# A change to a kernel

A Trainium2 kernel in Tile. Each change is traced through the code before it is run; then its result is given, and at the end why.

## The inputs

From the reference program:

~~~python
D_MODEL = 1024
BATCH = 1
SEQ = 512
DEPTH = 2
CHUNK = 64
N_META = 16
Q_BLOCK = 128
DIFF_HEADS = 4
DIFF_HEAD_DIM = 64
DIFF_V_DIM = 2 * DIFF_HEAD_DIM
FOX_HEADS = 8
FOX_HEAD_DIM = 64
DIFF_QK_W = DIFF_HEADS * 2 * DIFF_HEAD_DIM
DIFF_V_W = DIFF_HEADS * DIFF_V_DIM
FOX_W = FOX_HEADS * FOX_HEAD_DIM
EVEN_IN_W = 2 * DIFF_QK_W + DIFF_V_W + 3 * FOX_W + FOX_HEADS
EVEN_MIX_W = DIFF_V_W + FOX_W
RET_HEADS = 4
RET_QK_DIM = D_MODEL // RET_HEADS
RET_V_DIM = 2 * RET_QK_DIM
RET_QK_W = RET_HEADS * RET_QK_DIM
RET_V_W = RET_HEADS * RET_V_DIM
RET_IN_W = 2 * RET_QK_W + 2 * RET_V_W
D_FF = 4 * D_MODEL
N_EVEN = (DEPTH + 1) // 2
N_ODD = DEPTH // 2
DEEPNORM_ALPHA = (2 * DEPTH) ** 0.25
DEEPNORM_BETA = (8 * DEPTH) ** -0.25
LN_EPS = 1e-5
RMS_EPS = 1e-6
kernel_name = "hybrid_diff_fox_retention_deepnorm"
F32 = jnp.float32
_drawn_inputs = setup_inputs
def setup_inputs(seed: int = 0) -> dict:
    key = jax.random.key(seed)
    ks = jax.random.split(key, 13)
    def nrm(k, shape, scale):
        return jax.random.normal(k, shape, F32) * scale
    beta = DEEPNORM_BETA
    x = nrm(ks[0], (BATCH, SEQ, D_MODEL), 1.0)
    meta_tokens = nrm(ks[1], (N_META, D_MODEL), 1.0)
    even_col_scale = jnp.concatenate([
        jnp.ones((2 * DIFF_QK_W,), F32), jnp.full((DIFF_V_W,), beta, F32),
        jnp.ones((2 * FOX_W,), F32), jnp.full((FOX_W,), beta, F32),
        jnp.ones((FOX_HEADS,), F32)])
    even_w_in = nrm(ks[2], (N_EVEN, D_MODEL, EVEN_IN_W), D_MODEL ** -0.5) * even_col_scale
    even_f_bias = jnp.linspace(1.0, 6.0, FOX_HEADS, dtype=F32) + nrm(ks[3], (N_EVEN, FOX_HEADS), 0.1)
    diff_lambda = nrm(ks[4], (N_EVEN, 4, DIFF_HEAD_DIM), 0.1)
    diff_subln_g = 1.0 + nrm(ks[5], (N_EVEN, DIFF_V_DIM), 0.02)
    even_w_out = nrm(ks[6], (N_EVEN, EVEN_MIX_W, D_MODEL), EVEN_MIX_W ** -0.5 * beta)
    ret_col_scale = jnp.concatenate([
        jnp.ones((2 * RET_QK_W,), F32), jnp.full((RET_V_W,), beta, F32), jnp.ones((RET_V_W,), F32)])
    ret_w_in = nrm(ks[7], (N_ODD, D_MODEL, RET_IN_W), D_MODEL ** -0.5) * ret_col_scale
    ret_w_out = nrm(ks[8], (N_ODD, RET_V_W, D_MODEL), RET_V_W ** -0.5 * beta)
    ln_g = 1.0 + nrm(ks[9], (DEPTH, 2, D_MODEL), 0.02)
    ln_b = nrm(ks[10], (DEPTH, 2, D_MODEL), 0.02)
    ffn_w1 = nrm(ks[11], (DEPTH, D_MODEL, D_FF), D_MODEL ** -0.5 * beta)
    ffn_w2 = nrm(ks[12], (DEPTH, D_FF, D_MODEL), D_FF ** -0.5 * beta)
    return {"x": x, "meta_tokens": meta_tokens, "even_w_in": even_w_in, "even_f_bias": even_f_bias,
            "diff_lambda": diff_lambda, "diff_subln_g": diff_subln_g, "even_w_out": even_w_out,
            "ret_w_in": ret_w_in, "ret_w_out": ret_w_out, "ln_g": ln_g, "ln_b": ln_b,
            "ffn_w1": ffn_w1, "ffn_w2": ffn_w2}
def setup_inputs(seed=0):
    import zlib
    import numpy as np
    out = dict(_drawn_inputs(seed))
    spreads = {}
    factors = {'diff_lambda': 24.458, 'diff_subln_g': 8.0, 'even_f_bias': 3.433}
    for name, (base, spread) in spreads.items():
        noise = np.random.default_rng([zlib.crc32(name.encode()), seed]).standard_normal(out[name].shape)
        drawn = base * np.exp(spread * noise) if base else spread * noise
        out[name] = __import__('jax').numpy.asarray(drawn.astype(out[name].dtype))
    for name, factor in factors.items():
        out[name] = (out[name] * factor).astype(out[name].dtype)
    return out
~~~

## The kernel

This version passes the check below.

~~~python
import math
from contextlib import ExitStack
import concourse.bass as bass
import concourse.tile as tile
from concourse import mybir
from concourse._compat import with_exitstack
F32 = mybir.dt.float32
F32R = mybir.dt.float32r
AF = mybir.ActivationFunctionType
ALU = mybir.AluOpType
AX = mybir.AxisListType
P = 128
D = 1024
KT = D // P
SEQ = 512
META = 16
L = SEQ + META
HALF = L // 2
STACK = 6 * META
CHUNK = 64
DIFF_HEADS = 4
FOX_HEADS = 8
RET_HEADS = 4
DFF = 4096
NG = 4
ALPHA = math.sqrt(2.0)
LAM_INIT = 0.8 - 0.6 * math.exp(0.0)
LN_EPS = 1e-5
RMS_EPS = 1e-6
BIG = 1.0e30
SQ_SCALE = 2.0 ** -40
N_STAG = 6
N_PRE = 3
LAST_SPLIT = 256
AHEAD = 4
MEAN_AT, VAR_AT = 0, 2
GROUP = 2
RET_GROUP = 2
RET_VAR = 0
SQ_AT = 0
POWER_AT = 1
NORM_AT = 2
ON_ACT = 1
DLAG = 1
FLAG = 1
GATE = mybir.DependencyInfo(mybir.DependencyClass.NoSync, mybir.DependencyReason.SCHED_ONLY)
def weight_plan():
    plan = []
    qa, ka, va, qb, kb, vb = (512 * i for i in range(6))
    def wide(name, c0):
        for kk in range(4):
            plan.append(("B", name, 0, 256 * kk, c0))
    def tall(name, c0, r0=0):
        plan.append(("A", name, 0, r0, c0))
    wide("even_w_in", va)
    for p in range(8):
        q0, k0 = (qa + P * p, ka + P * p) if p < 4 else (qb + P * (p - 4), kb + P * (p - 4))
        if p == 4:
            wide("even_w_in", vb)
        tall("even_w_in", q0)
        tall("even_w_in", k0)
    for f in range(KT):
        tall("even_w_out", P * f)
    def mlp(layer):
        def up(g, f):
            plan.append(("A", "ffn_w1", layer, 0, D * g + P * f))
        def down(g, f):
            plan.append(("A", "ffn_w2", layer, D * g, P * f))
        for f in range(8):
            up(0, f)
        for g in range(NG):
            if g + 1 < NG:
                up(g + 1, 0)
                up(g + 1, 1)
            for f in range(KT):
                down(g, f)
            if g + 1 < NG:
                for f in range(2, 8):
                    up(g + 1, f)
    mlp(0)
    def ret_qk(h):
        for base in (0, 1024):
            for t in range(2):
                tall("ret_w_in", base + 256 * h + P * t)
    ret_qk(0)
    for h in range(RET_HEADS):
        wide("ret_w_in", 2048 + 512 * h)
        for t in range(4):
            tall("ret_w_in", 4096 + 512 * h + P * t)
        if h + 1 < RET_HEADS:
            ret_qk(h + 1)
        if h % 2:
            for c in range(4):
                for g in (h - 1, h):
                    plan.append(("C", "ret_w_out", 0, 512 * g, 256 * c))
    mlp(1)
    return plan
@with_exitstack
def kernel_body(
    ctx: ExitStack,
    tc: tile.TileContext,
    x: bass.AP,
    w: bass.AP,
    wfb: bass.AP,
    fbias: bass.AP,
    lamv: bass.AP,
    subln: bass.AP,
    lnp: bass.AP,
    c_nb: bass.AP,
    c_fm: bass.AP,
    c_rd: bass.AP,
    c_rm: bass.AP,
    c_id: bass.AP,
    c_mb: bass.AP,
    c_sel: bass.AP,
    c_e4: bass.AP,
    out: bass.AP,
):
    nc = tc.nc
    act, dve, pe = nc.scalar, nc.vector, nc.tensor
    plan = weight_plan()
    cpool = ctx.enter_context(tc.tile_pool(name="cpool", bufs=1))
    upool = ctx.enter_context(tc.tile_pool(name="upool", bufs=44))
    rpool = ctx.enter_context(tc.tile_pool(name="rpool", bufs=3))
    spool = ctx.enter_context(tc.tile_pool(name="spool", bufs=64))
    ps_mm = ctx.enter_context(tc.tile_pool(name="ps_mm", bufs=2, space=bass.MemoryType.PSUM))
    ps_s = ctx.enter_context(tc.tile_pool(name="ps_s", bufs=4, space=bass.MemoryType.PSUM))
    def both(dt=F32, name="u"):
        return upool.tile([P, 2, L], dt, tag="u", name=name)
    def two(dt=F32, name="u"):
        t = both(dt, name)
        return t[:, 0, :], t[:, 1, :]
    def flat(dt, name):
        return both(dt, name).rearrange("p a b -> p (a b)")[:, :1024]
    def bank(name="bank"):
        return ps_s.tile([P, 512], F32, tag="s", name=name)
    def two_banks(name="mm"):
        return ps_mm.tile([P, 2, 512], F32, tag="mm", name=name)
    def small(shape, name="sm"):
        return spool.tile(shape, F32, tag="sm", name=name)
    def f(t):
        return t.bitcast(F32)
    def dup(t, n):
        return t.rearrange("p (o n) -> p o n", o=1).broadcast_to([P, 2, n])
    def use_log_exp(after=None):
        if after is None:
            act.preload_act_table_set("natural_log_exp_and_others")
        else:
            with tc.issue_after(after.ins):
                act.preload_act_table_set("natural_log_exp_and_others")
    queue = {"next": 0, "used": 0, "ready": [], "open": None}
    marks = {}
    def prepare():
        i = queue["next"]
        if i == len(plan):
            return
        queue["next"] += 1
        raw = rpool.tile([P, 1024], F32, tag="raw", name="raw")
        load = nc.sync.dma_start(out=raw, in_=w[i])
        if i - AHEAD in marks:
            tc.add_manual_dep(load.ins, marks[i - AHEAD], GATE, reason="weights on time")
        wh, wl = flat(F32R, "wh"), flat(F32R, "wl")
        act.copy(out=wh, in_=raw)
        dve.tensor_tensor(out=wl, in0=raw, in1=f(wh), op=ALU.subtract)
        queue["ready"].append((wh, wl))
    def weights(kind, ahead=2):
        while queue["next"] < min(len(plan), queue["used"] + 1 + ahead):
            prepare()
        assert plan[queue["used"]][0] == kind
        queue["open"] = queue["used"]
        queue["used"] += 1
        wh, wl = queue["ready"].pop(0)
        k, n = {"A": (8, P), "B": (2, 512), "C": (4, 256)}[kind]
        return tuple(t.rearrange("p (k n) -> p k n", k=k, n=n) for t in (wh, wl))
    PASSES = ((0, 0), (0, 1), (1, 0))
    def product(outs, pairs, lo=0, hi=None):
        hi = len(pairs) if hi is None else hi
        for k in range(lo, hi):
            lhs, rhs = pairs[k]
            for i, (a, b) in enumerate(PASSES):
                for dst, sel in outs:
                    mm = pe.matmul(dst, lhsT=lhs[a], rhs=sel(rhs[b]), start=k == 0 and i == 0,
                                   stop=k == len(pairs) - 1 and i == 2)
                    if queue["open"] is not None:
                        marks[queue["open"]] = mm.ins.name
                        queue["open"] = None
    def cols(c0, n):
        return lambda t: t[:, c0:c0 + n]
    def stationary(wt, k):
        return [wt[0][:, k, :], wt[1][:, k, :]]
    def dense_parts(wt, xs, span):
        c0, n = span
        pairs = [[stationary(wt, k), xs[k]] for k in range(len(xs))]
        if n == L:
            ps = two_banks()
            outs = [(ps[:, 0, :HALF], cols(0, HALF)), (ps[:, 1, :HALF], cols(HALF, HALF))]
            return ps[:, :, :HALF], outs, pairs
        ps = bank()
        return ps[:, :n], [(ps[:, :n], cols(c0, n))], pairs
    def dense(wt, xs, span):
        ps, outs, pairs = dense_parts(wt, xs, span)
        product(outs, pairs)
        return ps
    def dense_steps(wt, xs, span, size, done):
        ps, outs, pairs = dense_parts(wt, xs, span)
        for lo in range(0, len(pairs), size):
            product(outs, pairs, lo, lo + size)
            if lo + size < len(pairs):
                yield
        done(ps)
    def run_all(steps):
        for _ in steps:
            pass
    def on(t, span):
        c0, n = span
        v = t[:, c0:c0 + n]
        if n == L:
            v = v.rearrange("p (a b) -> p a b", a=2)
        return v
    ident = cpool.tile([P, P], F32, name="ident")
    ones = cpool.tile([P, P], F32, name="ones")
    lnp_sb = cpool.tile([P, 4, 2, KT], F32, name="lnp_sb")
    sub_sb = cpool.tile([P, 1], F32, name="sub_sb")
    lam = cpool.tile([P, 1], F32, name="lam")
    fb_sb = cpool.tile([FOX_HEADS, 1], F32, name="fb_sb")
    mb_sb = cpool.tile([META, 16, META], F32, name="mb_sb")
    sm_d = cpool.tile([META, 8, META], F32, name="sm_d")
    sm_f = cpool.tile([META, 8, META], F32, name="sm_f")
    e4_sb = cpool.tile([P, 4, 4], F32, name="e4_sb")
    wfb_sb = cpool.tile([P, KT, FOX_HEADS], F32, name="wfb_sb")
    wfb_h = cpool.tile([P, KT, FOX_HEADS], F32R, name="wfb_h")
    hm = cpool.tile([P, KT, STACK], F32R, name="hm")
    km = cpool.tile([P, 2, 2, STACK], F32R, name="km")
    wfb_l = cpool.tile([P, KT, FOX_HEADS], F32R, name="wfb_l")
    FULL = (0, L)
    use_log_exp()
    def split(src, dst=None, rows=slice(0, P), n=L):
        src = src[:, :n]
        h, l = dst or two(F32R, "s")
        act.copy(out=h[rows, :n], in_=src)
        dve.tensor_tensor(out=l[rows, :n], in0=src, in1=f(h)[rows, :n], op=ALU.subtract)
        return h, l
    def split_span(ps, span, scale=1.0, dst=None):
        h, l = dst or two(F32R, "s")
        act.activation(out=on(h, span), in_=ps, func=AF.Copy, scale=scale)
        if scale == 1.0:
            dve.tensor_tensor(out=on(l, span), in0=ps, in1=on(f(h), span), op=ALU.subtract)
        else:
            dve.scalar_tensor_tensor(out=on(l, span), in0=ps, scalar=scale, in1=on(f(h), span),
                                     op0=ALU.mult, op1=ALU.subtract)
        return h, l
    xs = []
    for j in range(KT // 2):
        raw = both(F32, "xf")
        for i in range(2):
            nc.sync.dma_start(out=raw[:, i, :], in_=x[2 * j + i])
        for i in range(2):
            xs.append(split(raw[:, i, :]))
        prepare()
    lv_sb, b4_sb = two(F32, "lv_b4")
    lv_sb = lv_sb[:, :256].rearrange("p (a b) -> p a b", a=4)
    b4_sb = b4_sb[:, :512].rearrange("p (a b) -> p a b", a=4)
    sel = two(F32, "sel") + two(F32, "sel")[:1]
    nb = two(F32, "nb") + two(F32, "nb")
    fm = two(F32, "fm")[0]
    dve.memset(ones, 1.0)
    def load_constants():
        for h in range(DIFF_HEADS):
            nc.sync.dma_start(out=nb[h], in_=c_nb[h])
        nc.sync.dma_start(out=mb_sb, in_=c_mb)
        nc.sync.dma_start(out=lv_sb, in_=lamv)
        nc.sync.dma_start(out=ident, in_=c_id)
        nc.sync.dma_start(out=wfb_sb, in_=wfb)
        nc.sync.dma_start(out=fb_sb, in_=fbias)
        for j in range(3):
            nc.sync.dma_start(out=sel[j][0:FOX_HEADS, :512], in_=c_sel[j])
        nc.sync.dma_start(out=fm, in_=c_fm)
        nc.sync.dma_start(out=e4_sb, in_=c_e4[:, :16].rearrange("p (a b) -> p a b", a=4))
        nc.sync.dma_start(out=b4_sb[0:4], in_=c_e4[0:4, 16:].rearrange("p (a b) -> p a b", a=4))
        nc.sync.dma_start(out=sub_sb, in_=subln)
        nc.sync.dma_start(out=lnp_sb, in_=lnp)
    def split_stack(src, low, n):
        t = two(F32R, "st")[0]
        act.copy(out=t[:STACK, :n], in_=src)
        rows = slice(32 * low, 32 * low + 32)
        dve.tensor_tensor(out=t[rows, :n], in0=src[rows, :], in1=f(t)[rows, :n], op=ALU.subtract)
        return t
    BLOCKS = [(META + P * t, P) for t in range(4)] + [(0, META)]
    def value_block(xs, wts, t, dst=None):
        c0, n = BLOCKS[t]
        ps = bank("v_ps")
        for k in range(KT):
            for i, (a, b) in enumerate(PASSES):
                pe.matmul(ps[:n, :], lhsT=xs[k][b][:, c0:c0 + n], rhs=wts[k // 2][a][:, k % 2, :],
                          start=k == 0 and i == 0, stop=k == KT - 1 and i == 2)
        return split(ps[:n, :], dst=dst, rows=slice(0, n), n=512)
    def meta_value_block(wts):
        ps = bank("v_ps")
        for k in range(KT):
            for a in range(2):
                pe.matmul(ps[:STACK, :], lhsT=hm[:, k, :], rhs=wts[k // 2][a][:, k % 2, :], start=k == 0 and a == 0,
                          stop=k == KT - 1 and a == 1)
        return split_stack(ps[:STACK, :], 2, 512)
    def value_streamed(xs):
        accs = [bank("v_ps") for _ in range(4)] + [two_banks("vm_ps")[:, 0, :]]
        for k in range(KT):
            if k % 2 == 0:
                wt = weights("B", ahead=3)
            for t, (c0, n) in enumerate(BLOCKS):
                for i, (a, b) in enumerate(PASSES):
                    pe.matmul(accs[t][:n, :], lhsT=xs[k][b][:, c0:c0 + n], rhs=wt[a][:, k % 2, :],
                              start=k == 0 and i == 0, stop=k == KT - 1 and i == 2)
        return [split(accs[t][:n, :], rows=slice(0, n), n=512) for t, (c0, n) in enumerate(BLOCKS)]
    va = value_streamed(xs)
    load_constants()
    def q_steps(size, into):
        return dense_steps(weights("A"), xs, FULL, size,
                           lambda ps: into.append(split_span(ps, FULL, scale=-0.125)))
    def k_steps(size, into):
        return dense_steps(weights("A"), xs, FULL, size, lambda ps: into.append(split_span(ps, FULL)))
    def lam_terms():
        prod = two(F32, "prod")[0][:, :64]
        dots = [small([P, 1], "dot") for _ in range(2)]
        for i in range(2):
            dve.tensor_tensor_reduce(out=prod, in0=lv_sb[:, 2 * i, :], in1=lv_sb[:, 2 * i + 1, :], scale=1.0,
                                     scalar=0.0, op0=ALU.mult, op1=ALU.add, accum_out=dots[i])
            act.activation(out=dots[i], in_=dots[i], func=AF.Exp)
        dve.scalar_tensor_tensor(out=lam, in0=dots[0], scalar=LAM_INIT, in1=dots[1], op0=ALU.add, op1=ALU.subtract)
    R8 = slice(0, FOX_HEADS)
    def forget_sums():
        act.copy(out=wfb_h, in_=wfb_sb)
        dve.tensor_tensor(out=wfb_l, in0=wfb_sb, in1=f(wfb_h), op=ALU.subtract)
        ps = two_banks("fb_ps")
        product([(ps[R8, 0, :HALF], cols(0, HALF)), (ps[R8, 1, :HALF], cols(HALF, HALF))],
                [((wfb_h[:, k, :], wfb_l[:, k, :]), xs[k]) for k in range(KT)])
        z, e, t, r = (v[R8] for v in two(F32, "fz") + two(F32, "ft"))
        dve.tensor_scalar(out=z.rearrange("p (a b) -> p a b", a=2), in0=ps[R8, :, :HALF], scalar1=fb_sb,
                          scalar2=None, op0=ALU.add)
        dve.scalar_tensor_tensor(out=e, in0=z, scalar=-1.0, in1=z, op0=ALU.mult, op1=ALU.max)
        act.activation(out=e, in_=e, func=AF.Exp, scale=-1.0)
        dve.tensor_scalar(out=t, in0=e, scalar1=1.0, scalar2=None, op0=ALU.add)
        dve.tensor_scalar(out=r, in0=t, scalar1=-1.0, scalar2=None, op0=ALU.add)
        dve.tensor_tensor(out=e, in0=e, in1=r, op=ALU.subtract)
        act.activation(out=t, in_=t, func=AF.Ln)
        act.activation(out=r, in_=t, func=AF.Exp, scale=-1.0)
        dve.tensor_tensor(out=e, in0=e, in1=r, op=ALU.mult)
        dve.tensor_tensor(out=t, in0=t, in1=e, op=ALU.add)
        dve.scalar_tensor_tensor(out=z, in0=z, scalar=0.0, in1=t, op0=ALU.min, op1=ALU.subtract)
        dve.memset(r, 1.0)
        cum = two(F32, "cum")[0][R8]
        dve.tensor_tensor_scan(out=cum, data0=r, data1=z, initial=0.0, op0=ALU.mult, op1=ALU.add)
        one = two(F32R, "one")[0]
        act.copy(out=one[R8], in_=r)
        return [t[R8] for t in split(cum, rows=R8)] + [one[R8]]
    def forget_rows(srcs):
        selr = two(F32R, "selr") + two(F32R, "selr")[:1]
        for j in range(3):
            act.copy(out=selr[j][R8, :512], in_=sel[j][R8, :512])
        table = []
        for g in range(2):
            sides = two(F32R, "rows")
            for side in range(2):
                ps = two_banks("rows_ps")
                m = 2 * g + side
                for b in range(2):
                    for j in range(3):
                        pe.matmul(ps[:, b, :HALF], lhsT=selr[j][R8, P * m:P * m + P],
                                  rhs=srcs[j][:, b * HALF:b * HALF + HALF], start=j == 0, stop=j == 2)
                act.copy(out=on(sides[side], FULL), in_=ps[:, :, :HALF])
            table.append(sides)
        return table
    def score_tile(q, k, rows, i, bias, fox, e):
        keys, c0 = META + P * (i + 1), META + P * i
        segs = [(0, keys)] if keys <= 512 else [(0, HALF), (HALF, HALF)]
        init = 3.0e38
        for k0, n in segs:
            ps = bank("s_ps")
            ops = [(q[a][rows, c0:c0 + P], k[b][rows, k0:k0 + n]) for a, b in PASSES]
            if fox is not None:
                (fq, fk), base = fox
                ops.append((fq[base:base + 32, c0:c0 + P], fk[base:base + 32, k0:k0 + n]))
            for j, (lhs, rhs) in enumerate(ops):
                pe.matmul(ps[:, :n], lhsT=lhs, rhs=rhs, start=j == 0, stop=j == len(ops) - 1)
            off = P * (3 - i) + k0
            low = small([P, 1], "low")
            dve.tensor_tensor_reduce(out=e[:, k0:k0 + n], in0=ps[:, :n], in1=bias[:, off:off + n], scale=1.0,
                                     scalar=init, op0=ALU.add, op1=ALU.min, accum_out=low)
            init = low
        s = small([P, 1], "sum")
        act.activation(out=e, in_=e, func=AF.Exp, bias=init, scale=-1.0, accum_out=s)
        return s
    def key_tiles(tiles):
        return [tiles[0][:, :META + P], tiles[0][:, META + P:2 * META + 3 * P], tiles[1][:, :META + 3 * P], tiles[2]]
    def meta_scores(q, k, rows, fox, slot, into):
        ps = bank("sm_ps")
        ops = [(q[a][rows, :META], k[b][rows, :META]) for a, b in PASSES]
        if fox is not None:
            (fq, fk), base = fox
            ops.append((fq[base:base + 32, :META], fk[base:base + 32, :META]))
        for j, (lhs, rhs) in enumerate(ops):
            pe.matmul(ps[:META, :META], lhsT=lhs, rhs=rhs, start=j == 0, stop=j == len(ops) - 1)
        dve.tensor_tensor(out=into[:, slot % 8, :], in0=ps[:META, :META], in1=mb_sb[:, slot, :], op=ALU.add)
    def turn(ps_list):
        banks = [[(0, i) for i in range(4)], [(1, 1), (1, 2), (1, 3), (3, 3)], [(2, 2), (2, 3)]]
        turned = []
        for blocks in banks:
            ps = bank("t_ps")
            for c, (j, i) in enumerate(blocks):
                pe.transpose(out=ps[:, P * c:P * c + P], in_=ps_list[i][:, META + P * j:META + P * j + P],
                             identity=ident)
            n = P * len(blocks)
            turned.append(split(ps[:, :n], n=n))
        ps = bank("t_ps")
        for i in range(4):
            pe.transpose(out=ps[:META, P * i:P * i + P], in_=ps_list[i][:, :META], identity=ident)
        turned.append(split(ps[:META, :512], rows=slice(0, META), n=512))
        return turned
    def mix_values(turned, v, vc0, ps):
        spans = [(0, 0, P, 0, 512, 0), (1, 1, P, 0, 384, 128), (2, 2, P, 0, 256, 256), (1, 3, P, 384, 128, 384),
                 (3, 4, META, 0, 512, 0)]
        stacked = not isinstance(v[4], tuple)
        if stacked:
            spans = spans[:4]
        for s, (src, blk, rows, s0, n, o0) in enumerate(spans):
            for i, (a, b) in enumerate(PASSES):
                pe.matmul(ps[:, o0:o0 + n], lhsT=v[blk][a][:rows, vc0:vc0 + P], rhs=turned[src][b][:rows, s0:s0 + n],
                          start=s == 0 and i == 0, stop=s == 4 and i == 2)
        if stacked:
            pe.matmul(ps, lhsT=v[4][:STACK, vc0:vc0 + P], rhs=turned[3][:STACK, :512], start=False, stop=True)
    os_ = [None] * KT
    od_t = [both(F32, "od") for _ in range(2)]
    od = [od_t[h // 2][:, h % 2, :] for h in range(4)]
    def diff_scores(h, q, k, filler):
        pools = [two(F32, "e") for _ in range(3)]
        maps = [key_tiles([t[m] for t in pools]) for m in range(2)]
        sums = {}
        def finish(i):
            e0, e1 = maps[0][i], maps[1][i]
            r0, r1 = small([P, 1], "r"), small([P, 1], "r")
            dve.reciprocal(out=r1, in_=sums[i, 1])
            if ON_ACT:
                dve.tensor_tensor(out=r1, in0=r1, in1=lam, op=ALU.mult)
                act.activation(out=e1, in_=e1, func=AF.Copy, scale=r1)
            else:
                dve.tensor_scalar(out=e1, in0=e1, scalar1=r1, scalar2=lam, op0=ALU.mult, op1=ALU.mult)
            dve.reciprocal(out=r0, in_=sums[i, 0])
            dve.scalar_tensor_tensor(out=e0, in0=e0, scalar=r0, in1=e1, op0=ALU.mult, op1=ALU.subtract)
        for i in range(4):
            for m in (1, 0):
                sums[i, m] = score_tile(q, k, slice(64 * m, 64 * m + 64), i, nb[h], None, maps[m][i])
                if m == DLAG and i:
                    finish(i - 1)
            next(filler, None)
        finish(3)
        for m in range(2):
            meta_scores(q, k, slice(64 * m, 64 * m + 64), None, 2 * h + m, sm_d)
        return maps[0]
    def diff_mix(h, turned):
        ps = bank("o_ps")
        mix_values(turned, va, P * h, ps)
        act.copy(out=od[h][:, META:], in_=ps)
    def meta_softmax(s, n):
        mn, sm, rs = (small([META, 8], nm)[:, :n] for nm in ("mmn", "msm", "mrs"))
        wide = lambda t: t.rearrange("p (a o) -> p a o", o=1).broadcast_to([META, n, META])
        dve.tensor_reduce(out=mn, in_=s, axis=AX.X, op=ALU.min)
        dve.tensor_tensor(out=s, in0=s, in1=wide(mn), op=ALU.subtract)
        act.activation(out=s, in_=s, func=AF.Exp, scale=-1.0)
        dve.tensor_reduce(out=sm, in_=s, axis=AX.X, op=ALU.add)
        dve.reciprocal(out=rs, in_=sm)
        dve.tensor_tensor(out=s, in0=s, in1=wide(rs), op=ALU.mult)
    def meta_turn(p, n):
        ps = bank("mt_ps")
        for i in range(n):
            pe.transpose(out=ps[:META, META * i:META * i + META], in_=p[:, i, :], identity=ident[:META, :META])
        return split(ps[:META, :META * n], rows=slice(0, META), n=META * n)
    def diff_meta_probs():
        meta_softmax(sm_d, 8)
        pairs = sm_d.rearrange("p (h m) k -> p h m k", m=2)
        dve.tensor_scalar(out=pairs[:, :, 1, :], in0=pairs[:, :, 1, :], scalar1=lam[:META], scalar2=None, op0=ALU.mult)
        pm = two(F32, "pm")[0][:META, :64].rearrange("p (a b) -> p a b", a=4)
        dve.tensor_tensor(out=pm, in0=pairs[:, :, 0, :], in1=pairs[:, :, 1, :], op=ALU.subtract)
        return pm
    def diff_meta_mix(pm):
        pt = meta_turn(pm, 4)
        ps = bank("mo_ps")
        for h in range(4):
            for i, (a, b) in enumerate(PASSES):
                pe.matmul(ps[:, META * h:META * h + META], lhsT=va[4][a][:META, P * h:P * h + P],
                          rhs=pt[b][:META, META * h:META * h + META], start=i == 0, stop=i == 2)
        for j in range(2):
            act.copy(out=od_t[j][:, :, :META],
                     in_=ps[:, 2 * META * j:2 * META * j + 2 * META].rearrange("p (a b) -> p a b", a=2))
    R4 = slice(0, 4)
    def diff_squares():
        sqs = [both(F32, "sq") for _ in range(2)]
        for sq, od in zip(sqs, od_t):
            dve.tensor_scalar(out=sq, in0=od, scalar1=2.0 ** 100, scalar2=-2.0 ** 100, op0=ALU.min, op1=ALU.max)
            act.activation(out=sq, in_=sq, func=AF.Square, scale=SQ_SCALE)
        return sqs
    def diff_power(sqs):
        ms = two_banks("ms_ps")
        for j, sq in enumerate(sqs):
            for i in range(2):
                h = 2 * j + i
                for b in range(2):
                    pe.matmul(ms[R4, b, :HALF], lhsT=e4_sb[:, h, :], rhs=sq[:, i, b * HALF:b * HALF + HALF],
                              start=h == 0, stop=h == 3)
        m, k, r, u = (v[R4] for v in two(F32, "m4") + two(F32, "r4"))
        dve.tensor_scalar(out=m.rearrange("p (a b) -> p a b", a=2), in0=ms[R4, :, :HALF], scalar1=2.0 ** 60,
                          scalar2=RMS_EPS * SQ_SCALE * SQ_SCALE, op0=ALU.min, op1=ALU.add)
        dve.tensor_scalar(out=k, in0=m, scalar1=2.0 ** 41, scalar2=None, op0=ALU.is_lt)
        use_log_exp(act.activation(out=u, in_=m, func=AF.Sqrt))
        dve.reciprocal(out=r, in_=u)
        newton(r, m, u)
        dve.tensor_tensor(out=r, in0=r, in1=k, op=ALU.mult)
        dve.tensor_scalar(out=sub_sb, in0=sub_sb, scalar1=(1.0 - LAM_INIT) * SQ_SCALE, scalar2=None, op0=ALU.mult)
        return r
    def diff_norm(r):
        for h in range(4):
            bc = two_banks("bc_ps")
            for b in range(2):
                pe.matmul(bc[:, b, :HALF], lhsT=b4_sb[R4, h, :], rhs=r[:, b * HALF:b * HALF + HALF],
                          start=True, stop=True)
            dve.scalar_tensor_tensor(out=on(od[h], FULL), in0=on(od[h], FULL), scalar=sub_sb, in1=bc[:, :, :HALF],
                                     op0=ALU.mult, op1=ALU.mult)
            os_[h] = split(od[h])
    def newton(r, v, u):
        dve.tensor_tensor(out=u, in0=r, in1=r, op=ALU.mult)
        dve.tensor_tensor(out=u, in0=u, in1=v, op=ALU.mult)
        dve.tensor_scalar(out=u, in0=u, scalar1=-0.5, scalar2=1.5, op0=ALU.mult, op1=ALU.add)
        dve.tensor_tensor(out=r, in0=r, in1=u, op=ALU.mult)
    def fox_scores(h, q, k, filler):
        rows = slice(64 * (h % 2), 64 * (h % 2) + 64)
        fox = (fox_rows[h // 4], 32 * (h % 4))
        es = key_tiles(two(F32, "e") + two(F32, "e")[:1])
        def finish(i, s):
            r = small([P, 1], "r")
            dve.reciprocal(out=r, in_=s)
            dve.tensor_scalar(out=es[i], in0=es[i], scalar1=r, scalar2=None, op0=ALU.mult)
        for i in range(4):
            s = score_tile(q, k, rows, i, fm, fox, es[i])
            if FLAG:
                if i:
                    finish(i - 1, last)
                last = s
            else:
                finish(i, s)
            next(filler, None)
        if FLAG:
            finish(3, last)
        meta_scores(q, k, rows, fox, 8 + h, sm_f)
        return es
    def fox_mix(h, turned):
        rows = slice(64 * (h % 2), 64 * (h % 2) + 64)
        if h % 2 == 0:
            os_[4 + h // 2] = two(F32R, "o")
        dh, dl = os_[4 + h // 2]
        ps = bank("o_ps")
        mix_values(turned, vb, P * (h // 2), ps)
        act.copy(out=dh[rows, META:], in_=ps[rows, :])
        dve.tensor_tensor(out=dl[rows, META:], in0=ps[rows, :], in1=f(dh)[rows, META:], op=ALU.subtract)
    def fox_meta(h0, h1):
        n = h1 - h0
        p = sm_f[:, h0:h1, :]
        meta_softmax(p, n)
        pt = meta_turn(p, n)
        ps = bank("mo_ps")
        for h in range(h0, h1):
            c = META * (h - h0)
            for i, (a, b) in enumerate(PASSES):
                pe.matmul(ps[:, c:c + META], lhsT=vb[4][a][:META, P * (h // 2):P * (h // 2) + P],
                          rhs=pt[b][:META, c:c + META], start=i == 0, stop=i == 2)
        for h in range(h0, h1):
            rows = slice(64 * (h % 2), 64 * (h % 2) + 64)
            dh, dl = os_[4 + h // 2]
            src = ps[rows, META * (h - h0):META * (h - h0) + META]
            act.copy(out=dh[rows, :META], in_=src)
            dve.tensor_tensor(out=dl[rows, :META], in0=src, in1=f(dh)[rows, :META], op=ALU.subtract)
    sums = forget_sums()
    got = []
    run_all(q_steps(8, got))
    run_all(k_steps(8, got))
    lam_terms()
    def chain(*steps):
        for part in steps:
            yield from part()
    def qk_filler(size, into):
        return chain(lambda: q_steps(size, into), lambda: (yield_once()), lambda: k_steps(size, into))
    def yield_once():
        yield
    def value_filler(bw, into):
        for t in range(4):
            into.append(value_block(xs, bw, t))
            yield
    waiting = None
    bw, vb = None, []
    for h in range(4):
        q, k = got
        got = []
        if h < 3:
            filler = qk_filler(4, got)
            if h == 0:
                next(filler)
        else:
            bw = [weights("B") for _ in range(4)]
            filler = value_filler(bw, vb)
        es = diff_scores(h, q, k, filler)
        run_all(filler)
        if waiting is not None:
            diff_mix(h - 1, waiting)
        if h == 1:
            fox_rows = forget_rows(sums)
        waiting = turn(es)
    pm = diff_meta_probs()
    vb.append(value_block(xs, bw, 4))
    bw = None
    diff_mix(3, waiting)
    waiting = None
    run_all(q_steps(8, got))
    diff_meta_mix(pm)
    run_all(k_steps(8, got))
    y_t = []
    early = []
    for h in range(8):
        if h % 2 == 0:
            q, k = got
            got = []
        if h < 6:
            filler = (q_steps if h % 2 == 0 else k_steps)(2, got)
        else:
            if h == 6:
                for j in range(KT // 2):
                    t = both(F32, "y")
                    for i in range(2):
                        nc.sync.dma_start(out=t[:, i, :], in_=x[2 * j + i])
                    y_t.append(t)
            parts = dense_parts(weights("A"), os_[:6] + [None] * 2, FULL)
            early.append(parts)
            def some(parts):
                for lo in (0, 2, 4):
                    product(parts[1], parts[2], lo, lo + 2)
                    yield
            filler = some(parts)
        es = fox_scores(h, q, k, filler)
        run_all(filler)
        if waiting is not None:
            fox_mix(h - 1, waiting)
        if h == 4:
            fox_meta(0, 4)
        if h == SQ_AT:
            sqs = diff_squares()
        if h == POWER_AT:
            r4 = diff_power(sqs)
            sqs = None
        if h == NORM_AT:
            diff_norm(r4)
        waiting = turn(es)
    q = k = got = nb = fm = fox_rows = xs = None
    fox_mix(7, waiting)
    waiting = None
    fox_meta(4, 8)
    va = vb = None
    y = [y_t[k // 2][:, k % 2, :] for k in range(KT)]
    def rsqrt_of(ps, n, scale, eps_col):
        (r, v), (u, _) = ((a[:, :n], b[:, :n]) for a, b in (two(F32, "rs"), two(F32, "ru")))
        dve.tensor_scalar(out=v, in0=ps[:, :n], scalar1=scale, scalar2=(LN_EPS, RMS_EPS)[eps_col],
                          op0=ALU.mult, op1=ALU.add)
        act.activation(out=r, in_=v, func=AF.Ln)
        act.activation(out=r, in_=r, func=AF.Exp, scale=-0.5)
        newton(r, v, u)
        return r
    def sum_rows(acc, n):
        ps = bank("sum_ps")
        pe.matmul(ps[:, :n], lhsT=ones, rhs=acc[:, :n], start=True, stop=True)
        return ps
    def tile_sum(tiles, n):
        acc = tiles[0]
        for t in tiles[1:]:
            dve.tensor_tensor(out=acc, in0=acc, in1=t, op=ALU.add)
        dve.tensor_tensor(out=acc[:, 0, :], in0=acc[:, 0, :], in1=acc[:, 1, :], op=ALU.add)
        return acc[:, 0, :]
    def layer_norm(span, li, hs, final=False):
        c0, n = span
        ys = [t[:, :, c0:c0 + n] for t in y_t]
        acc = both(F32, "acc")[:, :, :n]
        dve.tensor_tensor(out=acc, in0=ys[0], in1=ys[1], op=ALU.add)
        yield
        dve.tensor_tensor(out=acc, in0=acc, in1=ys[2], op=ALU.add)
        yield
        dve.tensor_tensor(out=acc, in0=acc, in1=ys[3], op=ALU.add)
        acc = tile_sum([acc], n)
        yield
        mu = dup(sum_rows(acc, n)[:, :n], n)
        sqs = []
        total = bank("sum_ps") if final else None
        for j, t in enumerate(ys):
            dve.scalar_tensor_tensor(out=t, in0=mu, scalar=-1.0 / D, in1=t, op0=ALU.mult, op1=ALU.add)
            sq = both(F32, "sq")[:, :, :n]
            act.activation(out=sq, in_=t, func=AF.Square)
            sqs.append(sq)
            if final:
                for i in range(2):
                    pe.matmul(total[:, :n], lhsT=ones, rhs=sq[:, i, :], start=j == 0 and i == 0, stop=j == 3 and i == 1)
        if not final:
            acc = tile_sum(sqs, n)
            yield
            total = sum_rows(acc, n)
        else:
            yield
        r = dup(rsqrt_of(total, n, 1.0 / D, 0), n)
        for j, t in enumerate(ys):
            dve.tensor_tensor(out=t, in0=t, in1=r, op=ALU.mult)
            for i in range(2):
                k = 2 * j + i
                g, b = lnp_sb[:, li, 0, k:k + 1], lnp_sb[:, li, 1, k:k + 1]
                if hs is not None:
                    act.activation(out=hs[j][0][:, i, c0:c0 + n], in_=t[:, i, :], func=AF.Identity, bias=b, scale=g)
                if final and i:
                    dve.tensor_scalar(out=t[:, i, :], in0=t[:, i, :], scalar1=g, scalar2=b, op0=ALU.mult, op1=ALU.add)
                else:
                    act.activation(out=t[:, i, :], in_=t[:, i, :], func=AF.Identity, bias=b, scale=g)
                if hs is None:
                    nc.sync.dma_start(out=out[k][:, c0 - META:c0 - META + n], in_=t[:, i, :])
            if hs is not None:
                hh, hl = (v[:, :, c0:c0 + n] for v in hs[j])
                dve.tensor_tensor(out=hl, in0=t, in1=f(hh), op=ALU.subtract)
                if li == 1 and c0 == 0:
                    for i, v in enumerate((hh, hl)):
                        dst = hm[:, 2 * j:2 * j + 2, :].rearrange("p k (c a n) -> p k c a n", c=3, a=2)
                        act.copy(out=dst[:, :, :, i, :], in_=f(v)[:, :, :META].rearrange(
                            "p k (o n) -> p k o n", o=1).broadcast_to([P, 2, 3, META]))
    def new_hidden():
        tiles = [(both(F32R, "hh"), both(F32R, "hl")) for _ in range(KT // 2)]
        return tiles, [(tiles[k // 2][0][:, k % 2, :], tiles[k // 2][1][:, k % 2, :]) for k in range(KT)]
    def step(norm, times=1):
        for _ in range(times):
            next(norm, None)
    def interleave(runs, norm):
        for i, run in enumerate(runs):
            run(i)
            if i in (0, 3):
                step(norm)
        step(norm)
    def tail(jobs, full, a, b, norm):
        skip = KT - len(jobs)
        n = KT - N_STAG
        for get, run in jobs[:n - skip]:
            run(get(), full)
        held = [(get(), run) for get, run in jobs[n - skip:]]
        first, second = norm(a), norm(b)
        for i, (wt, run) in enumerate(held):
            run(wt, a)
            if i < N_PRE:
                prepare()
            if i + n in (3, 5, 7):
                step(first)
        def later(i):
            held[i][1](held[i][0], b)
            if i + N_PRE < len(held):
                prepare()
            if i + n in (3, 5, 7):
                step(second)
        interleave([later] * len(held), first)
        return second
    def together(held, xs, span, norm=None):
        parts = [dense_parts(wt, xs, span) for wt, _ in held]
        for j in range(KT // 2):
            for _, outs, pairs in parts:
                product(outs, pairs, 2 * j, 2 * j + 2)
            if norm is not None and j == MEAN_AT:
                step(norm)
        for (_, put), (ps, _, _) in zip(held, parts):
            put(ps, span)
    def begin(jobs, xs, a, b, norm):
        held = [(get(), put) for get, put in jobs]
        together(held[:GROUP], xs, a, norm)
        for i in range(GROUP, len(held)):
            together(held[i:i + 1], xs, a)
            if i == VAR_AT:
                step(norm)
        step(norm)
        together(held[:GROUP], xs, b)
        for i in range(len(held)):
            if i >= GROUP:
                together(held[i:i + 1], xs, b)
            prepare()
    def add_into(y, scale):
        def put(ps, span):
            if scale is None:
                dve.tensor_tensor(out=on(y, span), in0=on(y, span), in1=ps, op=ALU.add)
            else:
                dve.scalar_tensor_tensor(out=on(y, span), in0=on(y, span), scalar=scale, in1=ps,
                                         op0=ALU.mult, op1=ALU.add)
        return put
    def job(xs, put, kind="A"):
        return (lambda: weights(kind), lambda wt, span: put(dense(wt, xs, span), span))
    H1, H2 = (0, HALF), (HALF, HALF)
    E1, E2 = (META, LAST_SPLIT), (META + LAST_SPLIT, SEQ - LAST_SPLIT)
    S_FULL, S1, S2 = (META, SEQ), (META, SEQ // 2), (META + SEQ // 2, SEQ // 2)
    def squared(dst):
        def put(ps, span):
            r, s = two(F32, "relu")
            n = span[1]
            a = r[:, :n].rearrange("p (a b) -> p a b", a=2) if n == L else r[:, :n]
            act.activation(out=a, in_=ps, func=AF.Relu)
            gh, gl = (t[:, span[0]:span[0] + n] for t in dst)
            act.activation(out=gh, in_=r[:, :n], func=AF.Square)
            dve.tensor_tensor(out=s[:, :n], in0=r[:, :n], in1=r[:, :n], op=ALU.mult)
            dve.tensor_tensor(out=gl, in0=s[:, :n], in1=f(gh), op=ALU.subtract)
        return put
    def mlp(hs, full, a, b, norm, gs):
        for g in range(NG):
            nxt = []
            def up(into, upto):
                while len(into) < upto:
                    dst = two(F32R, "g")
                    get, run = job(hs, squared(dst))
                    run(get(), full)
                    into.append(dst)
            up(gs, 8)
            if g + 1 < NG:
                up(nxt, 2)
            jobs = [job(gs, add_into(y[k], ALPHA if g == 0 else None)) for k in range(KT)]
            if g + 1 < NG:
                for get, run in jobs:
                    run(get(), full)
                up(nxt, 8)
            else:
                return tail(jobs, full, a, b, norm)
            gs = nxt
    def mlp_start(hs, a, b, norm):
        gs = [two(F32R, "g") for _ in range(N_STAG)]
        begin([(lambda: weights("A"), squared(d)) for d in gs], hs, a, b, norm)
        return gs
    ht, hs = new_hidden()
    for k, (ps, outs, pairs) in enumerate(early):
        for i in (6, 7):
            pairs[i][1] = os_[i]
        product(outs, pairs, 6, 8)
        add_into(y[k], ALPHA)(ps, FULL)
    early = ps = outs = pairs = None
    norm = tail([job(os_, add_into(y[k], ALPHA)) for k in range(2, KT)], FULL, H1, H2,
                lambda span, t=ht: layer_norm(span, 0, t))
    os_ = None
    gs = mlp_start(hs, H1, H2, norm)
    ht, h2 = new_hidden()
    norm = mlp(hs, FULL, H1, H2, lambda span, t=ht: layer_norm(span, 1, t), gs)
    gs = None
    hs = h2
    def ret_consts(h):
        d, m = two(F32, "rd")
        nc.sync.dma_start(out=d[:, :512], in_=c_rd[h])
        nc.sync.dma_start(out=m[:STACK, :512], in_=c_rm[h])
        return d, m
    def ret_qk():
        dst = [two(F32R, "qk") for _ in range(4)]
        for t in range(4):
            span = S_FULL if t < 2 else FULL
            split_span(dense(weights("A"), hs, span), span, dst=dst[t])
        return dst[:2], dst[2:]
    def ret_start(norm):
        dst = [two(F32R, "qk") for _ in range(4)]
        aw = [weights("A") for _ in range(4)]
        bw = [weights("B") for _ in range(4)]
        v = [None] * 5
        held = [(aw[t], lambda ps, span, t=t: split_span(ps, span, dst=dst[t])) for t in range(4)]
        q1 = (META, HALF - META)
        together(held[:2], hs, q1, norm)
        together(held[2:], hs, H1)
        if RET_VAR == 0:
            step(norm)
        v[0] = value_block(hs, bw, 0)
        if RET_VAR == 1:
            step(norm)
        v[4] = meta_value_block(bw)
        step(norm)
        together(held[:RET_GROUP], hs, H2)
        together(held[RET_GROUP:], hs, H2)
        return dst[:2], dst[2:], v, bw
    def ret_scores(q, k, d, m):
        banks = [[(META, P, 0, 512)], [(META + P, P, P, 384), (META + 3 * P, P, 3 * P, P)],
                 [(META + 2 * P, P, 2 * P, 256)], [(0, STACK, 0, 512)]]
        turned = []
        for t in range(2):
            for a in range(2):
                act.copy(out=km[:, t, a, :].rearrange("p (c n) -> p c n", n=META), in_=f(k[t][a])[:, :META].rearrange(
                    "p (o n) -> p o n", o=1).broadcast_to([P, STACK // META, META]))
        for bi, blocks in enumerate(banks):
            s = two(F32, "s")[0]
            used = 0
            for k0, rows, q0, n in blocks:
                ps = bank("s_ps")
                i = 0
                for t in range(2):
                    for a, b in PASSES:
                        pe.matmul(ps[:rows, :n], lhsT=k[t][a][:, k0:k0 + rows] if bi < 3 else km[:, t, a, :],
                                  rhs=q[t][b][:, META + q0:META + q0 + n], start=i == 0, stop=i == 5)
                        i += 1
                src = m if bi == 3 else d
                dve.tensor_tensor(out=s[:rows, used:used + n], in0=ps[:rows, :n], in1=src[:rows, :n], op=ALU.mult)
                used += n
            turned.append(split(s, n=used) if bi < 3 else split_stack(s[:STACK, :used], 1, used))
        return turned
    def ret_values(turned, v):
        os_, sqs = [], []
        for j in range(2):
            o, sq = both(F32, "o")[:, :, :512], both(F32, "sq")[:, :, :512]
            for i in range(2):
                ps = bank("o_ps")
                mix_values(turned, v, P * (2 * j + i), ps)
                act.copy(out=o[:, i, :], in_=ps)
            act.activation(out=sq, in_=o, func=AF.Square)
            os_.append(o)
            sqs.append(sq)
        return os_, sqs
    def ret_gate(os_, sqs):
        acc = tile_sum(sqs, 512)
        gates = [both(F32, "gate")[:, :, :512] for _ in range(2)]
        for e in range(4):
            ps = dense(weights("A"), hs, S_FULL)
            silu = act.activation(out=gates[e // 2][:, e % 2, :], in_=ps, func=AF.Silu)
            if e == 0:
                use_log_exp(silu)
                r = dup(rsqrt_of(sum_rows(acc, 512), 512, 1.0 / 512, 1), 512)
                for o in os_:
                    dve.tensor_tensor(out=o, in0=o, in1=r, op=ALU.mult)
        use_log_exp(silu)
        ys = []
        for g, o in zip(gates, os_):
            dve.tensor_tensor(out=g, in0=g, in1=o, op=ALU.mult)
            yh, yl = both(F32R, "yh")[:, :, :512], both(F32R, "yl")[:, :, :512]
            act.copy(out=yh, in_=g)
            dve.tensor_tensor(out=yl, in0=g, in1=f(yh), op=ALU.subtract)
            ys += [(yh[:, i, :], yl[:, i, :]) for i in range(2)]
        return ys
    def out_jobs(ys, scale):
        held = []
        def out_job(c):
            t, j = c // 2, c % 2
            def get():
                if len(held) == t:
                    held.append([weights("C") for _ in range(2)])
                return held[t]
            def run(wts, span):
                c0, n = span
                ps = bank()
                pairs = [(stationary([p[:, :, P * j:P * j + P] for p in wts[i // 4]], i % 4), ys[i]) for i in range(8)]
                product([(ps[:, :n], cols(c0 - META, n))], pairs)
                add_into(y[c], scale)(ps[:, :n], span)
            return get, run
        return [out_job(c) for c in range(KT)]
    consts = ret_consts(0)
    q, k, v, bw = ret_start(norm)
    ys = []
    for h in range(RET_HEADS):
        if h:
            bw = [weights("B") for _ in range(4)]
            v = [None] * 5
        for t in range(5):
            if t == (0 if h == 2 else 2 if h == 0 else 1):
                turned = ret_scores(q, k, *consts)
            if v[t] is None:
                v[t] = value_block(hs, bw, t) if t < 4 else meta_value_block(bw)
        bw = None
        outs = ret_values(turned, v)
        turned = v = None
        ys += ret_gate(*outs)
        outs = None
        if h + 1 < RET_HEADS:
            consts = ret_consts(h + 1)
            q, k = ret_qk()
        if h % 2:
            jobs = out_jobs(ys, ALPHA if h == 1 else None)
            ys = []
            if h == 1:
                for get, run in jobs:
                    run(get(), S_FULL)
            else:
                ht, h2 = new_hidden()
                norm = tail(jobs, S_FULL, S1, S2, lambda span, t=ht: layer_norm(span, 2, t))
    jobs = None
    hs = h2
    ys = None
    gs = mlp_start(hs, S1, S2, norm)
    norm = mlp(hs, S_FULL, E1, E2, lambda span: layer_norm(span, 3, None, span is E2), gs)
    step(norm, 3)
def kernel(**inputs):
    import numpy as np
    import concourse.bacc as bacc
    from concourse.bass_utils import run_bass_kernel_spmd
    given = {k: np.asarray(v) for k, v in inputs.items()}
    f32 = np.float32
    x = np.concatenate([given["meta_tokens"], given["x"][0]], axis=0)
    tiles = []
    for kind, name, layer, r0, c0 in weight_plan():
        kt, n = {"A": (8, 128), "B": (2, 512), "C": (4, 256)}[kind]
        block = given[name][layer][r0:r0 + 128 * kt, c0:c0 + n]
        tiles.append(block.reshape(kt, 128, n).transpose(1, 0, 2).reshape(128, 1024))
    p = np.arange(P)[:, None]
    col = np.arange(L)[None, :]
    q_pos = META + 384 + p
    dist = np.abs(q_pos - col).astype(np.float64)
    hidden = (col + CHUNK - META) // CHUNK > (q_pos + CHUNK - META) // CHUNK
    slopes = 2.0 ** (-8.0 * np.arange(1, DIFF_HEADS + 1) / DIFF_HEADS)
    c_nb = np.stack([np.where(hidden, BIG, s * dist) for s in slopes])
    c_fm = np.where(col > q_pos, BIG, 0.0)
    log_gamma = np.log1p(-(2.0 ** (-5.0 - np.arange(RET_HEADS))))
    i = np.arange(512)[None, :]
    c_rd = np.stack([np.where(p // CHUNK > i // CHUNK, 0.0, np.exp(lg * np.abs(i - p)) / 16.0) for lg in log_gamma])
    m = np.arange(META)[:, None]
    c_rm = np.stack([np.tile(np.exp(lg * (i + META - m)) / 16.0, (STACK // META, 1)) for lg in log_gamma])
    mi, mj = np.arange(META)[:, None], np.arange(META)[None, :]
    c_mb = np.zeros((META, 16, META))
    for h in range(DIFF_HEADS):
        c_mb[:, 2 * h] = c_mb[:, 2 * h + 1] = slopes[h] * np.abs(mi - mj)
    c_mb[:, 8:] = np.where(mj > mi, BIG, 0.0)[:, None, :]
    c_sel = np.zeros((3, FOX_HEADS, 4, P))
    for h in range(FOX_HEADS):
        g, base = h // 4, 32 * (h % 4)
        c_sel[0, h, 2 * g, base] = -1.0
        c_sel[1, h, 2 * g, base + 1] = -1.0
        c_sel[2, 0, 2 * g, base + 2:base + 4] = 1.0
        c_sel[2, 0, 2 * g + 1, base:base + 2] = 1.0
        c_sel[0, h, 2 * g + 1, base + 2] = 1.0
        c_sel[1, h, 2 * g + 1, base + 3] = 1.0
    c_e4 = np.zeros((P, 16 + 4 * P))
    for h in range(4):
        c_e4[:, 5 * h] = 1.0 / P
        c_e4[h, 16 + P * h:16 + P * h + P] = 1.0
    layout = {
        "x": np.ascontiguousarray(x.T).reshape(KT, P, L),
        "w": np.stack(tiles),
        "wfb": given["even_w_in"][0][:, 3072:].reshape(KT, P, FOX_HEADS).transpose(1, 0, 2),
        "fbias": given["even_f_bias"][0].reshape(FOX_HEADS, 1),
        "lamv": np.broadcast_to(given["diff_lambda"][0], (P, 4, 64)),
        "subln": given["diff_subln_g"][0].reshape(P, 1),
        "lnp": np.stack([given["ln_g"].reshape(4, KT, P), given["ln_b"].reshape(4, KT, P)], axis=1).transpose(3, 0, 1, 2),
        "c_nb": c_nb.astype(f32),
        "c_fm": c_fm.astype(f32),
        "c_rd": c_rd.astype(f32),
        "c_rm": c_rm.astype(f32),
        "c_id": np.eye(P, dtype=f32),
        "c_mb": c_mb.astype(f32),
        "c_sel": c_sel.reshape(3, FOX_HEADS, 512).astype(f32),
        "c_e4": c_e4.astype(f32),
    }
    nc = bacc.Bacc("TRN2", target_bir_lowering=False, num_devices=1)
    arrays, args = {}, []
    for name, a in layout.items():
        a = np.ascontiguousarray(a)
        arrays[f"in_{name}"] = a
        args.append(nc.dram_tensor(f"in_{name}", a.shape, mybir.dt.from_np(a.dtype), kind="ExternalInput").ap())
    args.append(nc.dram_tensor("out", (KT, P, SEQ), F32, kind="ExternalOutput").ap())
    with tile.TileContext(nc, schedule_with_timeline_sim=True) as tc:
        kernel_body(tc, *args)
    r = run_bass_kernel_spmd(nc, [arrays], core_ids=[0])
    got = r.results[0]["out"].reshape(D, SEQ)
    return np.ascontiguousarray(got.T).reshape(1, SEQ, D)
~~~

## The check

Each version is built for the chip and then run in the instruction-level simulator with its race detector on. The run must end, and the outputs must be finite and agree with the reference within bounds. A version can fail by a data race, a semaphore race, a deadlock, NaN or inf, wrong values, a read of memory that it has not written, or a refusal by the build. The simulator fills memory that was never written with NaN and refuses most reads of bytes that still belong to an earlier tile. Tile gives a tile its slot at its first write; tiles of one tag take their slots in the order in which the code first writes them, while other ready work may be reordered; a deadlock over slots is found when the kernel is built.

## Change 1, to the kernel above

~~~diff
--- before.py
+++ after.py
@@ -37,6 +37,7 @@
 GROUP = 2
 RET_GROUP = 2
 RET_VAR = 0
+WIDE = 6
 SQ_AT = 0
 POWER_AT = 1
 NORM_AT = 2
@@ -400,16 +401,25 @@
         for j, (lhs, rhs) in enumerate(ops):
             pe.matmul(ps[:META, :META], lhsT=lhs, rhs=rhs, start=j == 0, stop=j == len(ops) - 1)
         dve.tensor_tensor(out=into[:, slot % 8, :], in0=ps[:META, :META], in1=mb_sb[:, slot, :], op=ALU.add)
-    def turn(ps_list):
+    def turn(ps_list, wide=True):
         banks = [[(0, i) for i in range(4)], [(1, 1), (1, 2), (1, 3), (3, 3)], [(2, 2), (2, 3)]]
-        turned = []
-        for blocks in banks:
-            ps = bank("t_ps")
+        def flip(ps, blocks):
             for c, (j, i) in enumerate(blocks):
                 pe.transpose(out=ps[:, P * c:P * c + P], in_=ps_list[i][:, META + P * j:META + P * j + P],
                              identity=ident)
-            n = P * len(blocks)
-            turned.append(split(ps[:, :n], n=n))
+        turned = []
+        if wide:
+            ps = two_banks("t_ps")
+            h, l = (both(F32R, "turned")[:, :, :512] for _ in range(2))
+            for b in range(2):
+                flip(ps[:, b, :], banks[b])
+            act.copy(out=h, in_=ps)
+            dve.tensor_tensor(out=l, in0=ps, in1=f(h), op=ALU.subtract)
+            turned = [(h[:, b, :], l[:, b, :]) for b in range(2)]
+        for blocks in banks[len(turned):]:
+            ps = bank("t_ps")
+            flip(ps, blocks)
+            turned.append(split(ps, n=P * len(blocks)))
         ps = bank("t_ps")
         for i in range(4):
             pe.transpose(out=ps[:META, P * i:P * i + P], in_=ps_list[i][:, :META], identity=ident)
@@ -610,7 +620,7 @@
             diff_mix(h - 1, waiting)
         if h == 1:
             fox_rows = forget_rows(sums)
-        waiting = turn(es)
+        waiting = turn(es, h < WIDE)
     pm = diff_meta_probs()
     vb.append(value_block(xs, bw, 4))
     bw = None
~~~

### Trace

1. Hunks in order.
 - Constant `WIDE = 6` is added.
 - `turn` gains `wide=True`, and an inner `flip(ps, blocks)` holds the transpose loop. When wide, blocks lists 0 and 1 go to one `two_banks("t_ps")` (pool `ps_mm`, tag "mm", bufs=2) instead of two `bank` tiles (pool `ps_s`, tag "s", bufs=4). Two `both(F32R, "turned")` tiles (tag "u") take the high and low halves, each with one copy or subtract over `[P, 2, 512]`. The third list and the META block stay on `bank`.
 - One call becomes `turn(es, h < WIDE)`, in the loop that also holds `if h == 1: fox_rows = forget_rows(sums)`.

2. `flip` on the wide tile. `ps[:, b, :]` is `[128, 512]`. For b=0 the four blocks fill columns 0-127, 128-255, 256-383 and 384-511. For b=1 there are also four blocks. All 1024 columns are therefore written before `act.copy(out=h, in_=ps)` reads them. Each transpose output lies inside one 2 KiB bank, and both operands stay F32 as before, so the operands remain legal.

3. The copy over two banks: is a `[P, 2, 512]` PSUM operand legal? The Trainium skill's page on advanced engine details says TRN2 can read multiple PSUM banks with a single instruction, and 1024 elements is within ScalarE's 4K PSUM limit. The subtract has one PSUM input, `ps`, and one SBUF input, `f(h)`, so the single-PSUM-input rule for VectorE holds. `h` and `l` are both `[:, :, :512]` of `[P, 2, 528]`, so the shapes agree.

4. The indices of the returned list. Wide: `turned` has entries 0 and 1, and `banks[len(turned):]` is evaluated once as `banks[2:]`, one list of two blocks. `split(ps, n=256)` slices `src[:, :n]`, so only the 256 written columns are read. Then META is appended as entry 3. `mix_values` reads sources 0, 0..512; 1, 0..384; 2, 0..256; 1, 384..512; 3, 0..512. Entry 1 holds (1,1), (1,2), (1,3), (3,3), so the layout matches. The names `h`, `l` and `b` are local to `turn`. Values are preserved.

5. SBUF tag "u": formerly each of the three lists took one `both` tile through `two`, three in all. Now the wide pair takes two and the third list takes one, again three. The META split is unchanged, so occupancy does not grow.

6. PSUM tag "mm": who holds the two slots at each `turn`? First trip, diff loop h=0: `diff_scores` runs with `qk_filler`, whose `dense_steps` tiles have been read by `split_span` in `done(ps)` by the time `run_all(filler)` finishes. Nothing keeps them after that, so `t_ps` gets a slot and frees it after the subtract. For h=1, `forget_rows` takes four "mm" tiles in turn, each copied out before `turn`. For h=3 the filler is `value_block`, on `bank`. All four diff heads have `h < 6` true, so the new argument is always True there and selects nothing.

7. That raises a question: which loop reaches h >= 6? The fox loop, `for h in range(8)`, ends with an unchanged `waiting = turn(es)`. The default is `wide=True`, so every fox head is wide, h=6 and h=7 included.

8. Fox trips 0 to 5. The filler is `q_steps` or `k_steps` with size 2, one "mm" tile, consumed by `run_all(filler)`. `diff_power` at h=1 takes `ms_ps`, read by its `tensor_scalar`; `diff_norm` at h=2 takes four `bc_ps`, each read on the spot. A `t_ps` after these finds a slot.

9. Fox trip h=6. `parts = dense_parts(weights("A"), os_[:6] + [None] * 2, FULL)` has n == L, so it calls `two_banks()`. `some` issues `product` for k 0..5 only, leaving the accumulation open, and `early.append(parts)` keeps it for later. Slot one of "mm" belongs to early[0]. `turn(es)` then takes slot two for `t_ps`, fills it, reads it twice and releases it.

10. Fox trip h=7. A second `dense_parts` makes another `two_banks()` for early[1], first written by `product(..., 0, 2)` in the filler. In tag order it follows the h=6 `t_ps` and takes the slot that tile freed. Now both "mm" slots hold early[0] and early[1].

11. When are those released? Their remaining accessors come after the loop: `pairs[i][1] = os_[i]` for i in (6, 7), `product(outs, pairs, 6, 8)`, then `add_into(y[k], ALPHA)(ps, FULL)`. A slot is freed only after all accesses to its tile, so it waits for the k=7 matmuls, which read `os_[7]`.

12. Who writes `os_[7]`? `fox_mix` sets `os_[4 + h // 2]`, so heads 6 and 7 fill it; head 7 writes rows 64-127 through `fox_mix(7, waiting)`. That `waiting` is the result of `turn(es)` at h=7: `mix_values` reads `turned[0]`, the `h` and `l` copied from that wide `t_ps`.

13. So the h=7 `t_ps` is the next first write on tag "mm" and needs a slot. Its slot needs early[0] or early[1] to end; each needs `os_[7]`; `os_[7]` needs the h=7 `t_ps`. Could reordering help? Tiles of one tag are first written in code order, so the h=7 `t_ps` cannot go ahead of early[1]. Even with it first, code order would be broken. The cycle has no exit.

14. Does the old code hold the same cycle? There, `turn` used only `bank`, and between the early[1] write at h=7 and the post-loop products the calls `score_tile`, `meta_scores`, `fox_mix` and `fox_meta` all take `bank`. No "mm" tile was requested in that window, so the two held slots did no harm. The wide tile is the first to ask for one there.

15. Remaining place: `ps_s` pressure. Wide heads need fewer `bank` tiles, two per `turn` in place of four, and each is released after its split. No cycle comes from that side.

16. Weighing: shapes, indices, coverage and operand rules close in steps 2 to 5. The slot cycle of step 13 is certain on every schedule and is met when slots are assigned at build, before any simulation. `h < WIDE` sits in the loop of four heads, where it never turns off, while the loop of eight keeps the default. The forecast is a deadlock over the two "mm" PSUM slots at fox head 7.

Verdict before the run: it deadlocks (chance of passing: 3 in 100).

### Result

The version deadlocked.

~~~text
DeadlockException: Deadlock detected!
Tile raw_3367 (needed by I-3368, InstDMACopy from kernel.py::160) is waiting for a slot of tag 'raw' (without tag= or offset=, a tile's tag is its name) of pool 'rpool' (bufs=3); all of that tag's slots are held by raw_3349, raw_3355, raw_3361.
Tile t_ps_3232 (needed by I-3235, InstMatmult from kernel.py::408) is waiting for a slot of tag 'mm' of pool 'ps_mm' (bufs=2); all of that tag's slots are held by mm_2962, mm_3113.
If the tiles on a line above must be live at the same time, raise bufs= for their tag or give some of them another tag.
  line 1064, in kernel: with tile.TileContext(nc, schedule_with_timeline_sim=True) as tc:
~~~

## Trying a fix

Steps 7 to 13 found it: `t_ps_3232` waits on tag 'mm' (bufs=2), held by `mm_2962` and `mm_3113`, the two `early` accumulators. The 'raw' line is likely a consequence. The fox call must pass `h < WIDE`, so heads 6 and 7 turn through `bank`.

~~~diff
--- before.py
+++ after.py
@@ -665,5 +665,5 @@
         if h == NORM_AT:
             diff_norm(r4)
-        waiting = turn(es)
+        waiting = turn(es, h < WIDE)
     q = k = got = nb = fm = fox_rows = xs = None
     fox_mix(7, waiting)
~~~

Fox heads 6 and 7 now request no "mm" tile for turning, so the two open accumulators can wait for `os_[7]` without blocking its producer. Heads 0 to 5 stay wide; their fillers are finished before `turn`, leaving a slot free. The narrow path takes four banks in turn, as originally, and the same number of "u" tiles. What remains is the first simulated run of the two-bank copy, which the traced shapes and coverage support. Chance of passing: 91 in 100.

The patched version passed the check.

The run confirms that the full "mm" tag was the fault and that wide turns elsewhere are sound under the check; the patched version was not run on a chip. The patch cures the fault for the check. It gives up the wide turn at fox heads 6 and 7, leaving ten of twelve turns wide. By step 9 head 6 finds a free slot, so `WIDE = 7` is another cure in principle, not run. `h < WIDE` in the four-head loop still selects nothing.

## Why change 1 failed

The deciding rule stands in the check: tiles of one tag are first written in code order, so the turn of head 7 cannot pass the two open accumulators, and a slot is free only after its tile's last use. Before the change the same two accumulators were open at the turn of head 7, but `turn` used only `bank`, from another pool, and asked nothing of the full tag.

On a chip. The build stops while the instructions are being ordered, so no program exists and nothing reaches a chip.

The trace in hindsight. The forecast was right. Step 7 noticed that the fox loop kept the default, and step 13 closed the cycle. The recounts hold: two "mm" slots, two held accumulators, heads 6 and 7 both filling `os_[7]` (4 + 6 // 2 = 7), and two `bank` tiles per wide `turn` in place of four. The trace did not foresee the second waiting tile in the message, the stalled `raw` load; it needs no separate fault, since the patched version passes with nothing changed there. Step 15's statement that `ps_s` makes no cycle fits that pass.

To carry over. When a helper is moved to a tag with few slots, list for every call site the tiles of that tag still open there, and check whether they fill all of its slots while their last readers depend on the helper's own result. When a guard limits the helper, check that it stands in the loop whose index can reach the limit.
